# A change to a kernel

A Trainium2 kernel in raw Bass. Each change is traced through the code before it is run; then its result is given, and at the end why.

## The inputs

From the reference program:

~~~python
D_MODEL = 1024
BATCH = 1
SEQ = 256
DEPTH = 1
CHUNK = 64
Q_BLOCK = 128
A_HEADS = 8
A_HEAD_DIM = D_MODEL // 16
A_WIDTH = A_HEADS * A_HEAD_DIM
POOL_WINDOWS = (2, 4, 8, 16)
POOL_GROUPS = len(POOL_WINDOWS)
POOL_WIDTH = D_MODEL // 4
POOL_GROUP_DIM = POOL_WIDTH // POOL_GROUPS
CONV_WIDTH = D_MODEL // 4
CONV_K = 3
N_BRANCH = 3
MIX_WIDTH = A_WIDTH + POOL_WIDTH + CONV_WIDTH
D_FF = 4 * D_MODEL
RMS_EPS = 1e-6
NEG_INF = -1e30
IN_COLS = 3 * A_WIDTH + A_HEADS + POOL_WIDTH + 3 * CONV_WIDTH + N_BRANCH * D_MODEL
MIX_WIDTH_2 = D_MODEL
HEAD_DIM = 64
A_WIDTH_2 = D_MODEL // 4
B_WIDTH = D_MODEL // 2
C_WIDTH = D_MODEL // 4
A_HEADS_2 = A_WIDTH_2 // HEAD_DIM
B_HEADS = B_WIDTH // HEAD_DIM
C_GROUPS = C_WIDTH // HEAD_DIM
IN_COLS_2 = 2 * A_WIDTH_2 + 3 * B_WIDTH + 2 * C_WIDTH
CHUNK_2 = 128
MOBA_BLOCK = 256
MOBA_TOPK = 3
Q_BLK = 64
CONV_WIDTH_2 = 31
MEM_LEN = 256
X_HEADS = 4
X_HEAD_DIM = D_MODEL // X_HEADS
D_FF_2 = 4 * D_MODEL
EPS = 1e-6
def setup_inputs(seed=0):
    out = dict(first_inputs(seed))
    for name, value in second_inputs(seed + 1).items():
        if name != "x":
            out[name + "_2"] = value
    return out
def setup_inputs(seed=0):
    import zlib
    import numpy as np
    out = dict(_drawn_inputs(seed))
    spreads = {}
    factors = {'g_mix_post': 2.904,
     'g_ff_pre': 2.889,
     'g_ff_post': 3.222,
     'b_f': 64.0,
     'pool_scale': 2.904,
     'gate_ln_g_2': 14.076,
     'gate_ln_b_2': 35.165,
     'b_s_2': 25.903,
     'b_dw_2': 3.026,
     'conv_gn_b_2': 20.365,
     'conv_gn_g_2': 4.137,
     'post_ffn_g_2': 2.732}
    for name, (base, spread) in spreads.items():
        noise = np.random.default_rng([zlib.crc32(name.encode()), seed]).standard_normal(out[name].shape)
        drawn = base * np.exp(spread * noise) if base else spread * noise
        out[name] = __import__('jax').numpy.asarray(drawn.astype(out[name].dtype))
    for name, factor in factors.items():
        out[name] = (out[name] * factor).astype(out[name].dtype)
    return out
~~~

## The kernel

This version passes the check below. Parts that the changes do not touch are left out, as marked.

~~~python
from contextlib import ExitStack
import numpy as np
import concourse.bass as bass
import concourse.mybir as mybir
from concourse.alu_op_type import AluOpType as ALU
F32 = mybir.dt.float32
F32R = mybir.dt.float32r
ACT = mybir.ActivationFunctionType
AX = mybir.AxisListType
P = 128
D = 1024
S = 256
NT = S // P
KD = D // P
UK = 2
UN = 512
RING = 4
NEG = -1e30
EPS = 1e-6
NH, DH = 8, 64
# ... lines 21 to 23 left out
FF_STEPS = 8
FF_LEAD, FF_NEXT, FF_BANKS = (0,), (2, 6), (0, 2)
# ... lines 26 to 31 stand in the diff
ROWS = (("b_ada", 2), ("g_mix_post", 0), ("b_ada", 5), ("g_ff_post", 0))
SMALL_LOADS = 5
# ... lines 34 to 92 left out
    for c0 in (2048, 512, 1024):
# ... lines 94 to 102 left out
def ada_source(t, a):
    w = t["w_ada"][0]
    if a < ADA_FIRST:
        rows = w[bass.ds((a % RING) * UK * P, UK * P)]
# ... lines 107 to 110 left out
def as_f32(ap):
    return ap.bitcast(F32)
# ... lines 113 to 116 left out
class Count:
    def __init__(self, sem, base):
        self.sem, self.base = sem, base
    def at(self, n):
        return self.sem, self.base + n
class Shared:
    def __init__(self, new, names):
        self.sems, self.n = {name: new(name) for name in names}, dict.fromkeys(names, 0)
    def stage(self, name, per):
        base = self.n[name]
        self.n[name] += per
        return Count(self.sems[name], base)
# ... lines 129 to 139 left out
    def scaled(self, tt, n=0):
# ... lines 141 to 169 left out
class Signals:
    def __init__(self, new):
# ... lines 172 to 178 left out
        self.fl_in = new("forget_weights_in")
        self.x_in = [new("x_in0"), new("x_in1")]
        self.row_cols_in = new("row_columns_in")
        self.ada_turned, self.ada_part = new("ada_blocks_turned"), new("ada_part_sums")
# ... lines 183 to 193 stand in the diff
        self.xqt, self.ff2t = Turn(turns, False), Turn(turns, False, by_tile=True)
        posts = Shared(new, Post.NAMES)
# ... lines 196 to 201 left out
        self.att1, self.att2, self.cross = Attention(attentions), Attention(attentions), Attention(attentions)
        self.mem_keys_hi, self.mem_keys, self.mem_values = new("mem_keys_hi"), new("mem_keys"), new("mem_values")
        self.value_hi, self.value_lo, self.prob_lo = new("mem_value_hi"), new("mem_value_lo"), new("cross_prob_lo")
        self.x_turned, self.v_part, self.v_sum = new("x_turned_out"), new("v_part"), new("v_sum")
        self.mix_cols_ps, self.mix_cols = new("mix_cols_ps"), new("mix_cols")
# ... lines 207 to 213 stand in the diff
        self.conv_in, self.conv_tap = new("conv_in"), new("conv_tap")
        self.mixers_ps, self.mixers_hi, self.mixers_br = new("mixers_ps"), new("mixers_hi"), new("mixers_br")
# ... lines 216 to 236 left out
class Memory:
    def __init__(self, nc, ctx):
        def sb(name, shape, dt=F32):
            return ctx.enter_context(nc.sbuf_tensor(name, [P] + shape, dt))
# ... lines 241 to 243 left out
        with nc.sbuf_tensor("ada_ring", [P, 2, UK, UN], F32) as ada_raw, nc.sbuf_tensor("ada_acc", [P, 4, UN], F32) as acc:
# ... lines 245 to 248 left out
        with nc.sbuf_tensor("h_f32", [P, KD, S], F32) as h_f32:
# ... lines 250 to 255 left out
        with nc.sbuf_tensor("mem_k", [P, KD, S], F32) as mem_k:
            spare_k = mem_k[:, :, :]
        self.mem_k_hi = sb("mem_k_hi", [KD, S], F32R)
        with nc.sbuf_tensor("mem_v", [P, NT, D], F32) as mem_v:
            self.mem_v = mem_v[:, :, :]
        self.value_lo = sb("mem_v_lo", [NT, D], F32R)
        gates = self.gates = sb("gates", [3 * KD, S])
        with nc.sbuf_tensor("q_T", [P, 4, S], F32) as q_T, nc.sbuf_tensor("k_T", [P, 4, S], F32) as k_T:
# ... lines 264 to 266 left out
        self.v_tok = sb("v_tok", [NT, NH * DH])
        mix = self.mix = sb("mix", [KD, S])
        soft = sb("softmax", [2, 384])
        with nc.sbuf_tensor("prob_T", [P, 2, 512], F32) as prob_T:
            probT = prob_T[:, :, :]
        self.cross_pT_hi = sb("cross_prob_T_hi", [2, 512], F32R)
        self.rows = sb("post_rows", [2, D])
        with nc.sbuf_tensor("ada_blocks_turned", [P, D], F32) as ada_turned:
# ... lines 275 to 277 left out
        self.row_cols = sb("row_columns", [2, 2, BLOCK])
        self.fold = sb("block_fold", [P])
# ... lines 280 to 286 stand in the diff
        self.half = sb("minus_half", [KD])
        self.adacol = sb("ada_cols", [32])
        self.silu_c = sb("silu_c", [KD])
        stat = self.stat = sb("stat", [32])
# ... lines 291 to 304 stand in the diff
        self.banks = ctx.enter_context(nc.psum_tensor("bank", [P, 8, UN], F32))
        self.bank = [self.banks[:, b, :] for b in range(8)]
        def floats(a, b):
            return gates[:, a:b].rearrange("p a s -> p (a s)").rearrange("p (e c) -> p e c", e=2)
        def two_units(buf):
            return buf.rearrange("p a b -> p (a b)").rearrange("p (r k n) -> p r k n", k=UK, n=UN)
        spare = [two_units(spare_k), two_units(self.mem_v[:, :, :])]
        self.ada_raw = [ada_raw[:, 0], ada_raw[:, 1], spare[0][:, 0], spare[0][:, 1], spare[1][:, 0], spare[1][:, 1]]
        self.mem = mix[:, :, :].rearrange("p a s -> p (a s)").rearrange("p (a d) -> p a d", a=NT)
        self.norm = gates[:, 0:8].rearrange("p a s -> p (a s)").rearrange("p (a d) -> p a d", a=NT)
# ... lines 315 to 328 stand in the diff
        self.conv_y2, self.conv_sq = mix[:, 4:6], pair(mix, 6)
        self.u_T, self.vg = mix[:, 0:2], mix[:, 2:4]
        self.ya = gates[:, 18:20]
# ... lines 332 to 334 left out
        self.soft1 = [soft] * 4
# ... lines 336 to 338 left out
        self.cross_prob = [gates[:, a:a + 2] for a in (16, 18, 8, 10)]
# ... lines 340 to 363 left out
    def then(self, ins):
        self.mark(ins)
        self.wait()
def parts():
    return [(e, tt, c0, c1) for e in range(2) for tt, (c0, c1) in enumerate(CUTS)]
def sp_program(nc, t, out, m, s):
    sp = nc.sync
    units = unit_sources(t)
    def load(u):
        if u >= RING:
            sp.wait_ge(s.lo_done, u - (RING - 1))
        tall = MEM_KE <= u < FF1 or MEM_K1 <= u < GELU2
        sp.dma_start(m.tall(m.raw, u) if tall else m.raw[:, m.slot(u)], units[u]).then_inc(s.raw_in[m.slot(u)], DMA)
    def load_ada(a):
        slot = ada_slot(a)
        if ada_before(a) is not None:
            sp.wait_ge(s.ada_used, ada_before(a) + 1)
            if ada_before(a) == ADA_DIRECT[0]:
                sp.wait_ge(s.mix_cols_ps, 1)
        dst = m.ada_raw[slot]
        for i, src in enumerate(ada_source(t, a)):
            sp.dma_start(dst[:, :, i * S:i * S + S] if a < ADA_FIRST else dst.rearrange("p k n -> p (k n)"),
                         src).then_inc(s.ada_in[slot], DMA)
    for tt in range(NT):
        sp.dma_start(m.x[:, tt, :], t["x"][0][tt * P:tt * P + P, :]).then_inc(s.x_in[tt], DMA)
# ... lines 389 to 392 left out
    for q in range(1, RING):
# ... lines 394 to 400 left out
        load(u + 3)
        load_ada(a + 3)
# ... lines 403 to 408 stand in the diff
    for tt in range(NT):
        for n in range(2):
            cs = slice(n * UN, n * UN + UN)
            sp.wait_ge(*s.post_ff2.x.at(2 * tt + n + 1))
            sp.dma_start(out[0][tt * P:tt * P + P, cs], m.x[:, tt, cs]).then_inc(s.out_done, DMA)
    sp.wait_ge(s.out_done, 2 * NT * DMA)
def act_program(nc, t, m, s):
    act = nc.scalar
    own = Own(act, s.act_own)
    bank, cols, stat, mix, gates = m.bank, m.cols, m.stat, m.mix, m.gates
    def hi(u):
        if u >= UNITS:
            return
        act.wait_ge(s.raw_in[m.slot(u)], (u // RING + 1) * DMA)
        if u >= RING:
            act.wait_ge(s.used, u - (RING - 1))
        act.copy(m.hi[:, m.slot(u)], m.raw[:, m.slot(u)]).then_inc(s.hi_done, 1)
    def after(u):
        hi(u + RING)
    def square_sum(turn, tt, src, junk=m.junk):
        act.activation(junk, src[:, tt, :], ACT.Square, accum_out=stat[:, tt:tt + 1]).then_inc(turn.squares.sem, 1)
# ... lines 430 to 434 left out
    def gain_hi(turn, gain, dst, pairs=range(KD // 2), ps=m.chunk_ps, single=None):
        for b in pairs:
            act.wait_ge(*turn.turned.at(b + 1))
            for k in (2 * b, 2 * b + 1):
                if b == single and k % 2:
                    act.wait_ge(*turn.lo.at(k))
                act.activation(dst[:, k, :], ps(k), ACT.Copy, scale=gain[:, k:k + 1]).then_inc(turn.hi.sem, 1)
# ... lines 442 to 448 left out
        for dst, done in ((m.h_hi, turn.hi), (m.h_f32, turn.made)):
            act.activation(dst[:, k, :], src, ACT.Identity, bias=m.adacol[:, k:k + 1],
                           scale=m.adacol[:, 8 + k:9 + k]).then_inc(done.sem, 1)
    def take_half(u_end, b, dst, sem):
        act.wait_ge(s.used, u_end)
        act.copy(dst, bank[b][:, :]).then_inc(sem, 1)
    def take_hi(u_end, b0, dst, sem):
        act.wait_ge(s.used, u_end)
        for i in range(2):
            act.copy(pair(dst, 2 * i), bank[b0 + i][:, :]).then_inc(sem, 1)
    def take_values(u_end, b0, n):
        act.wait_ge(s.used, u_end)
        for i in range(2):
            act.copy(m.mem_v[:, i, n * UN:n * UN + UN], bank[b0 + i][:, :]).then_inc(s.mem_values, 1)
    def load_row(dst, name, sem, c0=0):
        act.dma_start(dst, t[name][0:1, c0:c0 + D].broadcast_to([P, D])).then_inc(sem, DMA)
# ... lines 465 to 471 left out
        for tt in range(NT):
# ... lines 473 to 476 left out
        for e, tt, c0, c1 in parts():
# ... lines 478 to 484 left out
        for e, tt, c0, c1 in parts():
# ... lines 486 to 488 left out
    def take_both(a, g, b, turned):
        act.wait_ge(*a.turned.at(g + 1))
        act.copy(turned, m.banks[:, b:b + 2, 0:384]).then_inc(a.probT.sem, 1)
    def attended_hi(a, g, b, tile, n=1):
        act.wait_ge(*a.out.at(g + 1))
        act.copy(m.br_hi[:, tile:tile + n].rearrange("p a s -> p (a s)"), bank[b][:, 0:n * S]).then_inc(a.br_hi.sem, 1)
    act.dma_start(cols[:, :], t["columns"]).then_inc(s.cols_in, DMA)
    act.wait_ge(s.cols_in, DMA)
    act.activation(m.silu_c[:, :], cols[:, 0:KD], ACT.Silu).then_inc(s.silu_ok, 1)
    for tt in range(NT):
        act.wait_ge(s.x_in[tt], DMA)
        square_sum(s.xm, tt, m.x)
    for tt in range(NT):
        scale_rows(s.xm, tt, m.x, m.norm)
    for b in (1, 2, 3):
        act.wait_ge(*s.xm.turned.at(b + 1))
        act.copy(pair(m.h_f32, 2 * b), bank[4 + b][:, :]).then_inc(s.x_turned, 1)
    hi(0)
    def affine_quarter(q):
        act.wait_ge(s.mix_cols, 2 * q + 2)
        act.wait_ge(s.x_turned, q)
        for k in (UK * q, UK * q + 1):
            affine(s.xm, k, m.h_f32[:, k, :])
# ... lines 512 to 515 left out
    for q in range(RING - 1):
# ... lines 517 to 521 left out
        act.copy(m.v_more[q - 1] if q else m.v_tok[:, 0, :], bank[4 if q else 7][:, :]).then_inc(s.v_part, 1)
        hi(u + 3)
# ... lines 524 to 542 stand in the diff
    act.activation(m.fl_exp, m.fl_exp, ACT.Ln, bias=1.0).then_inc(s.fl_ln, 1)
# ... lines 544 to 549 stand in the diff
        act.wait_ge(s.ada_used, a)
        act.wait_ge(s.mix_cols_ps, RING)
# ... lines 552 to 554 left out
    def attention1(step):
        for g, at in enumerate(ATT1_AT):
            if step == at + 1:
                exponentials(s.att1, g, m.soft1[g])
            if step == at + 2:
                normalize(s.att1, g, m.soft1[g])
            if step == at + 4:
                take_both(s.att1, g, 6, m.turned1[g])
# ... lines 563 to 571 left out
    for c in range(6):
        for j in range(RING):
# ... lines 574 to 595 left out
            if i == 13:
# ... lines 597 to 601 left out
                act.copy(m.br_hi[:, 6:8, :], m.conv_y1).then_inc(s.mixers_hi, 1)
                act.dma_start(m.mem, t["mem_2"][0].rearrange("(a p) d -> p a d", p=P)).then_inc(s.mem_in, DMA)
    def merged_hi(n):
        for i in range(2):
            act.wait_ge(s.merged_turned, 2 * n + i + 1)
            act.copy(two(m.h_hi, 4 * n + 2 * i), m.merged_ps(n, i)).then_inc(s.merged_hi, 1)
    for j in range(2 * RING):
        after(BRANCH + j)
        if j < NT:
            if j == 0:
                act.wait_ge(s.mem_in, DMA)
                act.wait_ge(*s.att1.scores.at(4))
# ... lines 614 to 642 left out
    act.copy(pair(m.mem_k_hi, 4), bank[2][:, :]).then_inc(s.mem_keys_hi, 1)
    load_row(m.rows[:, 0, :], "post_mix_g_2", s.post_mix_row_in)
    def feed_forward(f, post, beside=None):
        def hidden_hi(j, w2_end, tile0):
            if w2_end is not None:
                act.wait_ge(s.used, w2_end)
            for i in range(2):
                act.wait_ge(*f.squared.at(2 * j + i + 1))
                act.copy(pair(m.br_hi, tile0 + 2 * i), pair(m.hid, 2 * i)).then_inc(f.hi.sem, 1)
# ... lines 652 to 710 left out
    for tt in range(NT):
# ... lines 712 to 725 left out
    for u0, dst, sem, b0 in ((Q2, m.qT, s.q2_out, 2), (K2, m.kT, s.k2_out, 0)):
# ... lines 727 to 800 left out
        for tt in range(NT):
# ... lines 802 to 814 left out
        for tt in range(NT):
# ... lines 816 to 878 left out
def dve_program(nc, m, s):
    dve = nc.vector
    own = Own(dve, s.dve_own)
    bank, cols, stat, mix, gates = m.bank, m.cols, m.stat, m.mix, m.gates
# ... lines 883 to 889 left out
    def ada():
# ... lines 891 to 902 left out
        if k == 0:
            dve.wait_ge(s.ada_in[slot], loads * DMA)
# ... lines 905 to 933 left out
    def gain_lo(turn, gain, dst_hi, dst_lo, pairs=range(KD // 2), ps=m.chunk_ps, single=None):
# ... lines 935 to 940 left out
    def shifted(turn, gain, shift, k):
        if k % 2 == 0:
            dve.wait_ge(*turn.hi.at(k + 2))
        dve.tensor_scalar(m.h_f32[:, k, :], m.chunk_ps(k), gain[:, k:k + 1], shift[:, k:k + 1], ALU.mult,
                          ALU.add).then_inc(turn.made.sem, 1)
# ... lines 946 to 952 left out
    def take_half(u_end, b, dst, sem):
        dve.wait_ge(s.used, u_end)
        dve.tensor_copy(dst, bank[b][:, :]).then_inc(sem, 1)
    def take_lo(hi_done, b0, hi, dst, sem, n=0):
        for i in range(2):
            dve.wait_ge(hi_done, n + i + 1)
            dve.tensor_tensor(pair(dst, 2 * i), bank[b0 + i][:, :], as_f32(pair(hi, 2 * i)), ALU.subtract).then_inc(sem, 1)
    def keys_lo(n, k):
        dve.wait_ge(s.mem_keys_hi, n + 1)
        dve.tensor_tensor(pair(m.mem_k_lo, k), bank[2][:, :], as_f32(pair(m.mem_k_hi, k)), ALU.subtract).then_inc(s.mem_keys, 1)
# ... lines 963 to 968 left out
    def ada_sum(n):
        dve.wait_ge(s.ada_turned, n + 1)
        dve.tensor_reduce(m.ada_part[:, n, :], m.ada_turned[:, :].rearrange("p (j c) -> p j c", c=BLOCK), AX.X,
                          ALU.add).then_inc(s.ada_part, 1)
    def folded_columns(b, c0, at, b_at, gain=None):
        for a in range(P // BLOCK):
            rows = slice(a * BLOCK, a * BLOCK + BLOCK)
            src = bank[b][rows, c0:c0 + BLOCK].rearrange("p (k a) -> p k a", a=P // BLOCK)[:, :, a]
# ... lines 977 to 979 left out
        else:
            own.then(ins)
            dst = m.adacol[:, at:at + KD]
            dve.scalar_tensor_tensor(out=dst, in0=dst, scalar=1.0, in1=cols[:, gain:gain + KD], op0=ALU.add,
                                     op1=ALU.mult).then_inc(s.ff_cols, 1)
    def folded_row(b, n, i):
        dve.wait_ge(s.row_folded, i + 1)
        dve.wait_ge(s.row_cols_in, DMA)
        part = m.ada_part[:, n, :]
        dve.tensor_tensor(part, bank[b][:, 0:BLOCK], m.row_cols[:, i, 0, :], ALU.add).then_inc(s.gate_row, 1)
        dve.wait_ge(s.gate_row, 3 * i + 1)
        dve.tensor_tensor(part, part, m.row_cols[:, i, 1, :], ALU.mult).then_inc(s.gate_row, 1)
    def spread_row(n, i):
        dve.wait_ge(s.gate_row, 3 * i + 2)
        dve.transpose(m.rows[:, i, :].rearrange("p (j c) -> p j c", c=BLOCK),
                      m.ada_part[:, n, :].unsqueeze(2).to_broadcast([P, BLOCK, BLOCK])).then_inc(s.gate_row, 1)
    def post_scale(post, n, tt, b, row, factor=None):
# ... lines 997 to 1004 left out
    def post_add(post, tt, width):
        dve.wait_ge(*post.scaled.at(post.nth(1, tt)))
        dve.wait_ge(*post.rstd.at(tt + 1))
        for n in range(D // width):
            cs = slice(n * width, n * width + width)
            dve.scalar_tensor_tensor(out=m.x[:, tt, cs], in0=m.norm[:, tt, cs], scalar=stat[:, 28 + tt:29 + tt],
                                     in1=m.x[:, tt, cs], op0=ALU.mult, op1=ALU.add).then_inc(post.x.sem, 1)
    def take_scores(a, g, b0, b1, soft, forget):
        dve.wait_ge(*a.scores.at(g + 1))
        mx, negmx, _ = m.pair_stats(g)
        for e, tt, c0, c1 in parts():
# ... lines 1016 to 1024 stand in the diff
                                               op0=ALU.mult, op1=ALU.add)
        ins.then_inc(a.logits.sem, 1)
        dve.wait_ge(*a.logits.at(g + 1))
        for e, tt, c0, c1 in parts():
            i = 2 * e + tt
            ins = dve.tensor_reduce(mx[:, i:i + 1], soft[:, e, c0:c1], AX.X, ALU.max)
# ... lines 1031 to 1036 left out
    def attended_lo(a, g, b, tile, n=1):
        dve.wait_ge(*a.br_hi.at(g + 1))
        flat = slice(tile, tile + n)
        dve.tensor_tensor(m.br_lo[:, flat].rearrange("p a s -> p (a s)"), bank[b][:, 0:n * S],
                          as_f32(m.br_hi[:, flat].rearrange("p a s -> p (a s)")), ALU.subtract).then_inc(a.br.sem, 1)
    def split_to_branch(src, tile, n, done):
        ks = slice(tile, tile + n)
        own.then(dve.tensor_copy(m.br_hi[:, ks, :], src))
        dve.tensor_tensor(m.br_lo[:, ks, :], src, as_f32(m.br_hi[:, ks, :]), ALU.subtract).then_inc(done, 1)
    dve.wait_ge(s.cols_in, DMA)
    dve.wait_ge(s.silu_ok, 1)
    def first_columns(chunk, b, done_ps, done):
# ... lines 1049 to 1051 left out
        dve.tensor_tensor(both_rows(m.adacol, 0), bank[b][:, 0:2 * P:P], both_rows(cols, B_ADA), ALU.add).then_inc(done, 1)
        dve.wait_ge(done, 1)
        scale = m.adacol[:, 8 + chunk:9 + chunk]
        dve.scalar_tensor_tensor(out=scale, in0=scale, scalar=1.0, in1=cols[:, G_MIX + chunk:G_MIX + chunk + 1],
                                 op0=ALU.add, op1=ALU.mult).then_inc(done, 1)
    def norm_columns(q, b):
# ... lines 1058 to 1060 left out
        dve.tensor_tensor(quarter(m.adacol, 0), bank[b][:, 0:4].rearrange("p (a b) -> p a b", b=2),
                          quarter(cols, B_ADA), ALU.add).then_inc(s.mix_cols, 1)
        dve.wait_ge(s.mix_cols, 2 * q + 1)
        scale = m.adacol[:, 8 + 2 * q:10 + 2 * q]
        dve.scalar_tensor_tensor(out=scale, in0=scale, scalar=1.0, in1=cols[:, G_MIX + 2 * q:G_MIX + 2 * q + 2],
                                 op0=ALU.add, op1=ALU.mult).then_inc(s.mix_cols, 1)
    def add_values(q):
# ... lines 1068 to 1073 left out
        dve.tensor_tensor(v, v, m.v_more[q - 1] if q < RING - 1 else bank[4][:, :], ALU.add).then_inc(s.v_sum, 1)
# ... lines 1075 to 1078 left out
    dve.tensor_tensor(m.lo[:, 0, 0, :], m.raw[:, 0, 0, :], as_f32(m.hi[:, 0, 0, :]), ALU.subtract).then_inc(s.lo_first, 1)
    first_columns(1, 0, s.mix_cols_ps, s.mix_cols)
    dve.tensor_tensor(m.lo[:, 0, 1, :], m.raw[:, 0, 1, :], as_f32(m.hi[:, 0, 1, :]), ALU.subtract).then_inc(s.lo_done, 1)
# ... lines 1082 to 1086 left out
    for q in range(RING - 1):
# ... lines 1088 to 1098 left out
            if q < RING - 2:
                ada()
# ... lines 1101 to 1114 stand in the diff
    dve.tensor_copy(m.v_tok[:, 1, :], bank[5][:, :]).then_inc(s.v_sum, 1)
    after(11)
    after(12)
# ... lines 1118 to 1124 stand in the diff
    dve.wait_ge(s.fl_sum, 2)
    dve.tensor_tensor(m.fl_z, m.fl_z, bank[4][rows, 0:S], ALU.add).then_inc(s.fl_sum, 1)
    dve.wait_ge(s.fl_sum, 3)
# ... lines 1128 to 1131 left out
    take_half(16, 7, pair(mix, 2), s.mixA_out)
    dve.wait_ge(s.fl_ln, 1)
# ... lines 1134 to 1143 stand in the diff
            dve.wait_ge(s.cum_ps, 1)
# ... lines 1145 to 1153 stand in the diff
    def attended1(step):
        for g, at in enumerate(ATT1_AT):
            if step == at + 5:
                attended_lo(s.att1, g, 6, g)
# ... lines 1158 to 1190 left out
    for n in range(2):
        for br, (units, banks) in enumerate(zip(((0, 1), (2,), (3,)), BRANCH_BANKS[n])):
            for j in units:
                u = BRANCH + RING * n + j
                if j == units[-1]:
# ... lines 1196 to 1201 left out
                    for i in range(2 if br else 0):
# ... lines 1203 to 1206 left out
                        dve.tensor_tensor(acc, acc, pair(gates, KD * br + 4 * n + 2 * i),
                                          ALU.add).then_inc(s.merged_sum if br == 2 else s.merged_two, 1)
# ... lines 1209 to 1251 left out
    dve.wait_ge(s.small_in, SMALL_LOADS * DMA)
    for tile in range(2):
        row = m.bs_row[:, tile, :]
        ins = dve.scalar_tensor_tensor(out=row, in0=bank[3][:, tile * P:tile * P + P],
                                       scalar=cols[:, C_LNB + tile:C_LNB + tile + 1], in1=row, op0=ALU.mult, op1=ALU.add)
# ... lines 1257 to 1338 left out
    for tt in range(NT):
# ... lines 1340 to 1376 left out
        for tt in range(NT):
# ... lines 1378 to 1460 left out
    for tt in range(NT):
# ... lines 1462 to 1471 left out
        for tt in range(NT):
# ... lines 1473 to 1480 left out
        for tt in range(NT):
# ... lines 1482 to 1524 left out
    dve.wait_ge(s.post_x_row_in, DMA)
# ... lines 1526 to 1528 left out
    def tile_low(tt, chunks):
        dve.wait_ge(s.tile_hi, KD * tt + chunks[-1] + 1)
        tok = slice(tt * P, tt * P + P)
        for k in chunks:
            dve.scalar_tensor_tensor(out=m.h_lo[:, k, tok], in0=m.tile_ps(tt, k), scalar=cols[:, G_FF2 + k:G_FF2 + k + 1],
                                     in1=as_f32(m.h_hi[:, k, tok]), op0=ALU.mult, op1=ALU.subtract).then_inc(s.tile_lo, 1)
    for tt in range(NT):
# ... lines 1536 to 1548 left out
    dve.wait_ge(s.post_ff_row_in, DMA)
    feed_forward(s.ff2, s.post_ff2, m.rows[:, 0, :], UN)
def pool_program(nc, t, m, s):
    pool = nc.gpsimd
    own = Own(pool, s.pool_own)
    stat, mix, gates, cols = m.stat, m.mix, m.gates, m.cols
    def then_sem(ins, sem, n):
        ins.then_inc(sem, 1)
        pool.wait_ge(sem, n)
# ... lines 1558 to 1562 left out
        ins = rstd(stat[:, tt:tt + 1], stat[:, 2 + tt:3 + tt], stat[:, 4 + tt:5 + tt], D)
# ... lines 1564 to 1566 left out
        for tt in range(NT):
# ... lines 1568 to 1572 left out
    def post_half(post, tt, c=1.0 / D):
# ... lines 1574 to 1576 left out
    def post_rstd(post, tt, c=1.0 / D):
        pool.wait_ge(*post.squares.at(post.nth(1, tt)))
        dst = stat[:, 28 + tt:29 + tt]
        own.then(pool.tensor_scalar(stat[:, 26 + tt:27 + tt], stat[:, 21 + 2 * tt:22 + 2 * tt], c,
                                    stat[:, 24 + tt:25 + tt], ALU.mult, ALU.add))
        ins = pool.tensor_tensor(dst, stat[:, 26 + tt:27 + tt], m.half[:, 0:1], ALU.pow)
# ... lines 1583 to 1585 left out
        for tt in range(NT):
            post_half(post, tt)
        for tt in range(NT):
            post_rstd(post, tt)
    own.then(pool.memset(m.ident[:, :], 0.0))
    then_sem(pool.affine_select(out=m.ident[:, :], in_=m.ident[:, :], compare_op=ALU.not_equal, fill=1.0, base=0,
                                pattern=[[-1, P]], channel_multiplier=1), s.ident_ok, 1)
    own.then(pool.memset(m.half[:, :], -0.5))
    then_sem(pool.memset(m.ones[:, :], 1.0), s.ones_ok, 1)
# ... lines 1595 to 1609 stand in the diff
    for a in (2, 3):
# ... lines 1611 to 1618 stand in the diff
    own.then(pool.memset(m.wpool[:, :, :], 0.0))
    own.then(pool.iota(m.cnt16[:, 2, :], pattern=[[1, 16]], base=1, channel_multiplier=0,
                       allow_small_or_imprecise_dtypes=True))
    for g, w in enumerate(WINDOWS):
# ... lines 1623 to 1625 left out
    then_sem(pool.memset(m.pad_u[:, :, :], 0.0), s.consts_ok, 1)
    pool.wait_ge(s.used, 3 * RING - 1)
# ... lines 1628 to 1635 stand in the diff
        c = 64 * (g % 2)
        pool.dma_start(m.wpool[c:c + 64, g // 2, c:c + 64], t["w_pool"][0][g]).then_inc(s.wpool_in, DMA)
    pool.wait_ge(s.fl_ps, 1)
    load_small(m.ws_T[:, :, :], t["w_s_T"])
# ... lines 1640 to 1645 stand in the diff
    for tile in range(2):
        own.then(pool.memset(m.win_a[:, 0:padw], 0.0))
        own.then(pool.memset(m.win_b[:, 0:padw], 0.0))
        own.then(pool.tensor_copy(m.pad_u[:, tile, padw:padw + S], mix[:, tile, :]))
        src = m.pad_u[:, tile, 0:padw + S]
        bufs = (m.win_a, m.win_b)
        for step in range(2 * tile + 2):
            shift = 2 ** step
            rows = slice(64, P) if step == 2 * tile + 1 else slice(0, P)
            dst = bufs[step % 2]
            own.then(pool.tensor_tensor(dst[rows, shift:padw + S], src[rows, shift:padw + S],
                                        src[rows, 0:padw + S - shift], ALU.add))
            if step == 2 * tile:
                low = dst
            src = dst
        for rows, buf in ((slice(0, 64), low), (slice(64, P), src)):
            own.then(pool.tensor_tensor(m.pooled[rows, tile, :], buf[rows, padw:padw + S], m.rcount[rows, tile, :],
                                        ALU.mult))
            ins = pool.tensor_tensor(m.pooled[rows, tile, :], m.pooled[rows, tile, :], mix[rows, tile, :], ALU.subtract)
            if tile == 1 and buf is src:
# ... lines 1666 to 1671 stand in the diff
             s.conv_in, 1)
    y = m.conv_y1
    for k in range(1, TAPS3):
        pool.wait_ge(s.conv_tap, k + 1)
        own.then(pool.tensor_tensor(y, y, m.conv_taps[k], ALU.add))
    then_sem(pool.tensor_tensor(y, y, mix[:, 4:6, :], ALU.mult), s.conv_ok, 1)
    norm_rows(s.mem)
    for tt in range(NT):
        post_half(s.post1, tt)
    for tt in range(NT):
        post_rstd(s.post1, tt)
        norm_tile(s.ff1t, tt)
    then_sem(pool.memset(m.pad_u[:, :, 0:TAPS31 - 1], 0.0), s.pad_zero, 1)
# ... lines 1685 to 1688 left out
    then_sem(rstd(var, m.gate_stat[:, 4:6], m.gate_stat[:, 6:8], 1), s.gate_rstd, 1)
    pool.wait_ge(s.conv_var, 1)
    then_sem(rstd(stat[:, 8:16], stat[:, 8:16], stat[:, 16:24], 1), s.conv_rstd, 1)
    post_rstds(s.post2)
    norm_both(s.xqt)
    then_sem(pool.tensor_scalar(m.r_logit, m.r_token, 1.0 / 16, 1.0, ALU.mult, ALU.mult), s.r_logit, 1)
    for tt in range(NT):
# ... lines 1696 to 1698 left out
    then_sem(pool.tensor_tensor(m.r2, m.r_token, m.r_token, ALU.mult), s.r2_ok, 1)
    own.then(pool.tensor_tensor(m.r4, m.r2, m.r2, ALU.mult))
    own.then(pool.tensor_scalar(m.r4, m.r4, 1.0 / D, 1.0, ALU.mult, ALU.mult))
    for tt in range(NT):
        post_half(s.post_ff2, tt, m.r4[:, tt:tt + 1])
        post_rstd(s.post_ff2, tt, m.r4[:, tt:tt + 1])
def pe_program(nc, m, s):
    pe = nc.tensor
    bank, mix = m.bank, m.mix
# ... lines 1708 to 1716 left out
    def lead_features(u, k0, x_hi, x_lo, banks, first, last, turn):
        pe.wait_ge(s.lo_done, u + 1)
        slot = m.slot(u)
        for k in range(UK):
            pe.wait_ge(*turn.hi.at(k0 + k + 1))
            for f in range(4):
                fc = slice(f * P, f * P + P)
                out = bank[banks[f // 2]][:, (f % 2) * S:(f % 2) * S + S]
                pe.matmul(out, m.hi[:, slot, k, fc], x_hi[:, k0 + k, :], start=first and k == 0 and f % 2 == 0, stop=False,
                          skip_group_check=True)
# ... lines 1727 to 1734 left out
    def lead_tokens(u, k0, x_hi, x_lo, outs, first, last, turn, claims):
        pe.wait_ge(s.hi_done, u + 1)
        slot = m.slot(u)
        for k in range(UK):
            pe.wait_ge(*turn.hi.at(k0 + k + 1))
            for tt in reversed(range(NT)):
# ... lines 1741 to 1743 left out
                pe.matmul(outs[tt], x_hi[:, k0 + k, tok], m.hi[:, slot, k, :], start=first[tt] and k == 0, stop=False,
                          skip_group_check=True)
            pe.wait_ge(*((s.lo_first, 1) if u == k == 0 else (s.lo_done, u + 1)))
            for tt in reversed(range(NT)):
                tok = slice(tt * P, tt * P + P)
                pe.matmul(outs[tt], x_hi[:, k0 + k, tok], m.lo[:, slot, k, :], start=False, stop=False,
                          skip_group_check=True)
# ... lines 1751 to 1772 left out
    def unit_features(u, k0, x_hi, x_lo, banks, first, last, tiles=4, beside=None):
# ... lines 1774 to 1827 left out
    def transposes(turn, src, tt, chunks, ps=m.chunk_ps):
# ... lines 1829 to 1832 left out
    def turn_normed(turn, ahead=None):
        claim(4, 5, 6, 7)
        for tt in range(NT):
# ... lines 1836 to 1843 left out
        for tt in range(NT):
# ... lines 1845 to 1857 left out
    def memory_slab(u, n, b0, after=None, beside=None):
# ... lines 1859 to 1872 left out
    pe.wait_ge(s.ident_ok, 1)
    pe.wait_ge(s.ones_ok, 1)
    pe.wait_ge(s.x_in[0], DMA)
# ... lines 1876 to 1890 left out
                norm_columns(q, 4)
        return beside
# ... lines 1893 to 1899 stand in the diff
        mm.then_inc(s.fl_ps, 1)
        free[4] = s.fl_sum, 3
    def cumulative():
        claim(6)
        pe.wait_ge(s.cum_rows, 1)
        for tt in range(NT):
            ins = pe.transpose(bank[6][:, tt * NH:tt * NH + NH], m.cum_rows[0:NH, tt * P:tt * P + P], m.ident[0:NH, 0:NH])
        ins.then_inc(s.cum_ps, 1)
        free[6] = s.cum_out, 1
    def first_sums(b, chunk, w, rhs, first, last):
        for i in range(2):
            c = (2 * i + chunk) * P
            mm = pe.matmul(bank[b][:, i * P:i * P + P], w[:, c:c + P], rhs, start=first and i == 0, stop=last,
                           skip_group_check=True)
# ... lines 1914 to 1916 left out
    pe.wait_ge(s.silu_ok, 1)
    pe.wait_ge(s.ada_in[a], 2 * DMA)
# ... lines 1919 to 1942 left out
                free[0] = free[1] = s.q_out, 2
# ... lines 1944 to 1966 stand in the diff
        for e in range(2):
            for c in range(0, 3 * P, P):
                ins = pe.transpose(bank[banks[e]][:, c:c + P], soft[:, e, c:c + P], m.ident[:, :])
        ins.then_inc(a.turned.sem, 1)
        free[banks[0]] = free[banks[1]] = a.probT.at(g + 1)
    def attend(a, g, b, turned):
        claim(b)
        pe.wait_ge(*a.probT.at(g + 1))
        for e in range(2):
            vc = slice((2 * g + e) * DH, (2 * g + e) * DH + DH)
# ... lines 1977 to 1983 left out
    def beside1(step):
        here = ATT1_AT.index(step) if step in ATT1_AT else None
        turn = ATT1_AT.index(step - 5) if step - 5 in ATT1_AT else None
        turned = ATT1_AT.index(step - 6) if step - 6 in ATT1_AT else None
        if here is None and turn is None and turned is None:
            return None
        def beside(i):
            if turned is not None and i == (1 if turned == 2 else 0):
                if turned == 0:
                    pe.wait_ge(s.v_sum, 4)
                attend(s.att1, turned, 6, m.turned1[turned])
            if i == 1 and turn is not None:
                turn_prob(s.att1, turn, (6, 7), m.soft1[turn])
            if here is None:
                return
            if i == 0:
                claim(4, 5)
# ... lines 2001 to 2011 stand in the diff
            claim(FOLD_BANK)
            pe.wait_ge(s.consts_ok, 1)
# ... lines 2014 to 2029 left out
    for c in range(6):
        b0 = 2 * ((c + 1) % 2)
        claim(b0, b0 + 1)
        for j in range(RING):
# ... lines 2034 to 2037 left out
            if i == 13:
                claim(7)
                pe.wait_ge(s.pooled, 1)
                pe.wait_ge(s.wpool_in, 4 * DMA)
# ... lines 2042 to 2059 left out
    for n in range(2):
        for br, (units, banks) in enumerate(zip(((0, 1), (2,), (3,)), BRANCH_BANKS[n])):
            claim(*banks)
            if n == 0 and br == 0:
                pe.wait_ge(*s.att1.br.at(4))
# ... lines 2065 to 2090 left out
    for tt in range(NT):
# ... lines 2092 to 2099 left out
    for n, tt in BY_HALF:
# ... lines 2101 to 2107 left out
    def first_slab_by_tile(u0, turn):
        def product(tt, k, x, w, start=False, stop=False):
            return pe.matmul(bank[tt][:, :], x[:, k, tt * P:tt * P + P], w[:, m.slot(u0 + k // UK), k % UK, :], start=start,
                             stop=stop, skip_group_check=True)
        def rounded(tt, chunks, w):
            pe.wait_ge(s.hi_done if w is m.hi else s.lo_done, u0 + chunks[0] // UK + 1)
# ... lines 2114 to 2199 left out
        for n, tt in BY_HALF:
# ... lines 2201 to 2257 left out
    def gate_mix():
# ... lines 2259 to 2261 left out
        for h in range(4):
            for tt in range(NT):
                c0 = (h // 2) * S + tt * P
# ... lines 2265 to 2353 left out
    def cross_scores(h):
# ... lines 2355 to 2358 left out
        for tt in range(NT):
# ... lines 2360 to 2364 left out
        mm.then_inc(s.cross.scores.sem, 1)
        free[b] = s.cross.exp.at(h + 1)
    def cross_turn(h):
        claim(6)
        pe.wait_ge(*s.cross.prob.at(h + 1))
        for kt in range(NT):
            for tt in range(NT):
                c0 = kt * S + tt * P
# ... lines 2373 to 2420 left out
    def turn_tile(tt, n):
        pe.wait_ge(*s.post_x.x.at(2 * tt + n + 1))
        for k in range(4 * n, 4 * n + 4):
            ins = pe.transpose(m.tile_ps(tt, k), m.x[:, tt, k * P:k * P + P], m.ident[:, :])
        ins.then_inc(s.tile_turned, 1)
    for tt in range(NT):
        for i, (n, k) in list(enumerate(XO_ORDER))[XO_AHEAD:]:
# ... lines 2428 to 2435 left out
                mm.then_inc(s.post_x.ahead.sem, 1)
    for n, tt in BY_HALF:
# ... lines 2438 to 2443 stand in the diff
        sp_program(nc, t, out, m, s)
        act_program(nc, t, m, s)
# ... lines 2446 to 2448 left out
_INS = ["x", "c", "w_ada", "b_ada", "g_mix_pre", "g_mix_post", "g_ff_pre", "g_ff_post", "w_in", "b_f", "w_pool",
# ... lines 2450 to 2475 left out
~~~

## The check

Each version is built for the chip and then run in the instruction-level simulator with its race detector on. The run must end, and the outputs must be finite and agree with the reference within bounds. A version can fail by a data race, a semaphore race, a deadlock, NaN or inf, wrong values, a read of memory that it has not written, or a refusal by the build. The simulator fills memory that was never written with NaN and refuses most reads of bytes that still belong to an earlier tile.

## Change 1, to the kernel above

~~~diff
--- before.py
+++ after.py
@@ -26,6 +26,7 @@
 CUTS = ((0, P), (P, P + S))
 DMA = 16
 FL_LO = 32
+KEYS_AFTER = 22
 BLOCK = 32
 FOLD_BANK = 7
 GATE_M, FF_SHIFT, FF_SCALE, GATE_F = range(4)
@@ -183,11 +184,11 @@
         self.post_mix_row_in, self.post_x_row_in, self.post_ff_row_in = (
             new("post_mix_row_in"), new("post_x_row_in"), new("post_ff_row_in"))
         self.out_done = new("out_done")
-        self.ident_ok, self.mask_ok, self.dist_ok, self.consts_ok, self.wsT_ok, self.pad_zero = (
-            new("ident_ok"), new("mask_ok"), new("dist_ok"), new("consts_ok"), new("wsT_ok"), new("pad_zero"))
+        self.ident_ok, self.dist_ok, self.consts_ok, self.wsT_ok, self.pad_zero = (
+            new("ident_ok"), new("dist_ok"), new("consts_ok"), new("wsT_ok"), new("pad_zero"))
         self.lo_first, self.first_cols_ps, self.first_cols = new("lo_first"), new("first_cols_ps"), new("first_cols")
         self.ones_ok = new("ones_ok")
-        self.silu_ok, self.pick_ok, self.rcount_ok = new("silu_ok"), new("pick_ok"), new("rcount_ok")
+        self.silu_ok, self.rcount_ok = new("silu_ok"), new("rcount_ok")
         turns = Shared(new, Turn.NAMES)
         self.xm, self.mem = Turn(turns, True, made=KD), Turn(turns, True)
         self.ff1t, self.in2t = Turn(turns, True, halves=(1, 2), made=KD), Turn(turns, True)
@@ -207,7 +208,8 @@
         self.q_out, self.k_out = new("q_out"), new("k_out")
         self.fl_split, self.fl_ps, self.fl_sum, self.fl_neg, self.fl_ln, self.cum_rows = (
             new("w_fl_split"), new("fl_ps"), new("fl_sum"), new("fl_neg"), new("fl_ln"), new("cum_rows"))
-        self.cum_ps, self.cum_out, self.key_sums = new("cum_ps"), new("cum_out"), new("cum_by_keys")
+        self.cum_ps, self.cum_out = new("cum_ps"), new("cum_out")
+        self.keys_out, self.keys_in, self.keys_masked = new("key_sums_out"), new("key_sums_in"), new("key_sums_masked")
         self.row_folded, self.gate_row = new("row_folded"), new("gate_rows_made")
         self.mixA_out, self.mixB_out = new("mixA_out"), new("mixB_out")
         self.pooled, self.conv_ok = new("pooled"), new("conv_ok")
@@ -280,7 +282,6 @@
         self.pad_u = sb("pad_u", [2, 30 + S])
         self.ident = sb("ident", [P])
         self.ones = sb("ones", [P])
-        self.mask = sb("mask", [S])
         self.dist = sb("neg_dist", [S])
         self.blockmean = sb("block_mean", [P])
         self.cols = sb("vector_columns", [N_COLS])
@@ -291,14 +292,11 @@
         att = self.att = sb("softmax_stats", [48])
         self.stats6 = sb("bn_stats", [2, 6])
         self.w_fl = sb("w_fl", [KD, NH])
-        self.key_sums = sb("cum_by_keys", [S], F32R)
-        self.low_rows = sb("minus_one_in_low_rows", [1])
-        self.pick = sb("head_picker", [NH], F32R)
         self.cum8 = sb("cum_log_f_8", [NT, NH])
         self.bf_col = sb("b_f_column", [1])
         self.rcount = sb("pool_rcount", [2, S])
         self.wpool = sb("w_pool_blocks", [2, P])
-        with nc.sbuf_tensor("w_fl_parts", [P, KD, FL_LO + 2 * NH], F32R) as fl_parts:
+        with nc.sbuf_tensor("w_fl_parts", [P, KD, FL_LO + NH], F32R) as fl_parts:
             self.fl_parts = fl_parts[:, :, :]
         self.ws_T = sb("w_s_T", [4, P])
         self.bs_row = sb("b_s_rows", [2, P])
@@ -315,14 +313,14 @@
         self.junk = gates[:, 20:24].rearrange("p a s -> p (a s)")
         self.win_a = gates[:, 12:14].rearrange("p a s -> p (a s)")
         self.win_b = gates[:, 14:16].rearrange("p a s -> p (a s)")
-        rows = slice(0, 2 * NH)
+        rows = slice(0, NH)
         self.fl_exp, self.fl_z, self.fl_part, self.fl_relu = (gates[rows, a, :] for a in (16, 21, 22, 23))
         self.cum_plain, self.cum_rows = self.fl_part, self.fl_z
-        self.key_round = gates[:, 17, :].bitcast(F32R)
         self.pooled = gates[:, 18:20]
         self.conv_y1 = gates[:, 16:18]
         self.conv_taps = [gates[:, 16:18], gates[:, 12:14], gates[:, 14:16]]
         self.cnt16 = att[:, :].rearrange("p (a w) -> p a w", w=16)
+        self.key_sums = self.rows[:, 1, :].rearrange("p (h c) -> p h c", c=P), self.h_f32
         self.r_token = stat[:, 4:6]
         self.v_more = [pair(gates, 8), pair(gates, 10)]
         self.hid = self.h_f32[:, 0:4]
@@ -403,6 +401,9 @@
         load(u + 4)
     for u in range(ADA_FIRST - RING + 1, UNITS):
         load(u)
+        if u == KEYS_AFTER:
+            sp.wait_ge(s.keys_out, DMA)
+            sp.dma_start(m.key_sums[1], t["key_sums"].unsqueeze(0).broadcast_to([P, NH, S])).then_inc(s.keys_in, DMA)
         for a in range(ADA_FIRST, ADA_UNITS):
             if ada_at(a) == u + 1:
                 load_ada(a)
@@ -524,19 +525,16 @@
         hi(u + 4)
         affine_quarter(q + 1)
         hi(u + 5)
-    fl_twice = m.w_fl[:, :, :].unsqueeze(2).to_broadcast([P, KD, 2, NH])
-    def fl_pairs(c):
-        return m.fl_parts[:, :, c:c + 2 * NH].rearrange("p k (a h) -> p k a h", a=2)
     act.wait_ge(s.consts_ok, 1)
-    act.wait_ge(s.fl_in, 3 * DMA)
-    act.copy(fl_pairs(0), fl_twice).then_inc(s.fl_split, 1)
+    act.wait_ge(s.fl_in, 2 * DMA)
+    act.copy(m.fl_parts[:, :, 0:NH], m.w_fl[:, :, :]).then_inc(s.fl_split, 1)
     for u in range(10, 13):
         after(u)
     take_half(14, 0, pair(m.qT, 0), s.q_out)
     after(13)
     take_half(15, 2, pair(m.kT, 0), s.k_out)
     act.wait_ge(s.fl_ps, 1)
-    act.copy(m.fl_part, bank[4][FL_LO:FL_LO + 2 * NH, 0:S]).then_inc(s.fl_sum, 1)
+    act.copy(m.fl_part, bank[4][FL_LO:FL_LO + NH, 0:S]).then_inc(s.fl_sum, 1)
     after(14)
     act.wait_ge(s.fl_neg, 1)
     own.then(act.activation(m.fl_exp, m.fl_exp, ACT.Exp))
@@ -544,6 +542,8 @@
     take_half(16, 6, pair(mix, 0), s.mixA_out)
     act.dma_start(m.row_cols[:, :, :, :], t["row_columns"]).then_inc(s.row_cols_in, DMA)
     after(15)
+    act.wait_ge(s.cum_rows, 1)
+    act.dma_start(t["key_sums"], m.cum_rows).then_inc(s.keys_out, DMA)
     def ada_begin():
         a = ADA_FIRST
         act.wait_ge(s.ada_in[ada_slot(a)], ada_loads(a) * DMA)
@@ -1016,9 +1016,9 @@
             src = bank[b1 if e else b0][:, c0:c1]
             keys = slice(P, S) if tt == 0 else slice(0, S)
             if forget:
-                ins = dve.scalar_tensor_tensor(out=soft[:, e, c0:c1], in0=src,
-                                               scalar=m.cum8[:, tt, 2 * g + e:2 * g + e + 1], in1=m.mask[:, keys],
-                                               op0=ALU.add, op1=ALU.add)
+                head = 2 * g + e
+                ins = dve.scalar_tensor_tensor(out=soft[:, e, c0:c1], in0=src, scalar=m.cum8[:, tt, head:head + 1],
+                                               in1=m.key_sums[tt][:, head, :], op0=ALU.add, op1=ALU.add)
             else:
                 slope = 2.0 ** (-8.0 * (2 * g + e + 1) / NH)
                 ins = dve.scalar_tensor_tensor(out=soft[:, e, c0:c1], in0=m.dist[:, keys], scalar=8.0 * slope, in1=src,
@@ -1101,14 +1101,10 @@
         lo(u + 5)
     dve.wait_ge(s.consts_ok, 1)
     dve.wait_ge(s.ident_ok, 1)
-    dve.tensor_tensor(m.pick[0:2 * NH, :], m.ident[0:2 * NH, 0:NH], m.ident[0:2 * NH, NH:2 * NH],
-                      ALU.add).then_inc(s.pick_ok, 1)
     dve.reciprocal(m.rcount[:, :, 0:16], m.cnt16[:, 0:2, :]).then_inc(s.rcount_ok, 1)
     after(10)
     dve.wait_ge(s.fl_split, 1)
-    dve.tensor_tensor(m.fl_parts[:, :, FL_LO:FL_LO + 2 * NH].rearrange("p k (a h) -> p k a h", a=2),
-                      m.w_fl[:, :, :].unsqueeze(2).to_broadcast([P, KD, 2, NH]),
-                      as_f32(m.fl_parts[:, :, 0:2 * NH]).rearrange("p k (a h) -> p k a h", a=2),
+    dve.tensor_tensor(m.fl_parts[:, :, FL_LO:FL_LO + NH], m.w_fl[:, :, :], as_f32(m.fl_parts[:, :, 0:NH]),
                       ALU.subtract).then_inc(s.fl_split, 1)
     for q in (1, 2, 3):
         add_values(q)
@@ -1118,7 +1114,7 @@
     take_half(14, 1, pair(m.qT, 2), s.q_out)
     after(13)
     take_half(15, 3, pair(m.kT, 2), s.k_out)
-    rows = slice(0, 2 * NH)
+    rows = slice(0, NH)
     dve.wait_ge(s.fl_sum, 1)
     dve.scalar_tensor_tensor(out=m.fl_z, in0=bank[4][rows, S:2 * S], scalar=m.bf_col[rows, :], in1=m.fl_part, op0=ALU.add,
                              op1=ALU.add).then_inc(s.fl_sum, 1)
@@ -1134,10 +1130,6 @@
     dve.wait_ge(s.fl_neg, 2)
     own.then(dve.tensor_tensor_scan(m.cum_plain, m.fl_relu, m.fl_exp, 0.0, ALU.add, ALU.add))
     dve.tensor_scalar(m.cum_rows, m.cum_plain, 8.0, None, ALU.mult).then_inc(s.cum_rows, 1)
-    dve.wait_ge(s.cum_rows, 1)
-    own.then(dve.tensor_copy(m.key_round[rows, :], m.cum_rows))
-    dve.scalar_tensor_tensor(out=m.key_sums[rows, :], in0=as_f32(m.key_round[rows, :]), scalar=m.low_rows[rows, :],
-                             in1=m.cum_rows, op0=ALU.mult, op1=ALU.add).then_inc(s.key_sums, 1)
     after(15)
     def attention1(step):
         if step == 1:
@@ -1145,9 +1137,9 @@
             dve.tensor_scalar(m.cum8[:, :, :].rearrange("p a h -> p (a h)"), bank[6][:, 0:2 * NH], -1.0, None,
                               ALU.mult).then_inc(s.cum_out, 1)
             dve.wait_ge(s.cum_out, 1)
-            dve.wait_ge(s.mask_ok, 1)
         for g, at in enumerate(ATT1_AT):
             if step == at:
+                dve.wait_ge(s.keys_masked, 2)
                 take_scores(s.att1, g, 4, 5, m.soft1[g], True)
             if step == at + 2:
                 reciprocals(s.att1, g)
@@ -1595,15 +1587,10 @@
     norm_rows(s.xm)
     def load_small(dst, src):
         pool.dma_start(dst, src).then_inc(s.small_in, DMA)
-    own.then(pool.memset(m.mask[:, :], 0.0))
-    then_sem(pool.affine_select(out=m.mask[:, :], in_=m.mask[:, :], compare_op=ALU.is_ge, fill=8 * NEG, base=P,
-                                pattern=[[-1, S]], channel_multiplier=1), s.mask_ok, 1)
     own.then(pool.iota(m.dist[:, :], pattern=[[1, S]], base=-P, channel_multiplier=-1,
                        allow_small_or_imprecise_dtypes=True))
     then_sem(pool.affine_select(out=m.dist[:, :], in_=m.dist[:, :], compare_op=ALU.is_ge, fill=NEG, base=P,
                                 pattern=[[-1, S]], channel_multiplier=1), s.dist_ok, 1)
-    own.then(pool.memset(as_f32(m.pick[:, :]), 0.0))
-    own.then(pool.memset(as_f32(m.key_sums[:, :]), 0.0))
     own.then(pool.memset(as_f32(m.fl_parts), 0.0))
     block = m.fold[:, 0:BLOCK]
     own.then(pool.tensor_tensor(block, m.ident[:, 0:BLOCK], m.ident[:, BLOCK:2 * BLOCK], ALU.add))
@@ -1611,8 +1598,6 @@
         own.then(pool.tensor_tensor(block, block, m.ident[:, a * BLOCK:a * BLOCK + BLOCK], ALU.add))
     for a in (1, 2, 3):
         own.then(pool.tensor_copy(m.fold[:, a * BLOCK:a * BLOCK + BLOCK], block))
-    own.then(pool.memset(m.low_rows[:, :], -1.0))
-    own.then(pool.memset(m.low_rows[0:NH, :], 0.0))
     own.then(pool.memset(m.blockmean[:, :], 0.0))
     own.then(pool.memset(m.blockmean[0:64, 0:64], 1.0 / 64))
     own.then(pool.memset(m.blockmean[64:128, 64:128], 1.0 / 64))
@@ -1628,8 +1613,7 @@
     fl_at = 3 * NH * DH
     pool.dma_start(m.w_fl[:, :, :], t["w_in"][0][:, fl_at:fl_at + NH].rearrange("(k p) n -> p k n",
                                                                                 p=P)).then_inc(s.fl_in, DMA)
-    for i in range(2):
-        pool.dma_start(m.bf_col[i * NH:i * NH + NH, :], t["b_f"][0:1, :].rearrange("o h -> h o")).then_inc(s.fl_in, DMA)
+    pool.dma_start(m.bf_col[0:NH, :], t["b_f"][0:1, :].rearrange("o h -> h o")).then_inc(s.fl_in, DMA)
     for h in range(4):
         load_small(m.bs_row[64 * (h % 2):64 * (h % 2) + 64, h // 2, :], t["b_s_2"][0][h:h + 1, :].broadcast_to([64, P]))
     for g in range(4):
@@ -1640,6 +1624,11 @@
     pool.wait_ge(s.small_in, SMALL_LOADS * DMA)
     then_sem(pool.affine_select(out=m.ws_T[:, :, :], in_=m.ws_T[:, :, :], compare_op=ALU.is_ge, fill=0.0, base=0,
                                 pattern=[[0, 4], [1, P]], channel_multiplier=-1), s.wsT_ok, 1)
+    def mask_keys():
+        pool.wait_ge(s.keys_in, DMA)
+        for i, dst in enumerate((m.key_sums[0], m.key_sums[1][:, :, P:S])):
+            then_sem(pool.affine_select(out=dst, in_=m.key_sums[1][:, :, i * P:i * P + P], compare_op=ALU.is_ge, fill=8 * NEG,
+                                        base=0, pattern=[[0, NH], [-1, P]], channel_multiplier=1), s.keys_masked, i + 1)
     pool.wait_ge(s.mixA_out, 2)
     pool.wait_ge(s.rcount_ok, 1)
     padw = 16
@@ -1666,6 +1655,8 @@
                 then_sem(ins, s.pooled, 1)
             else:
                 own.then(ins)
+            if tile == 0 and buf is low:
+                mask_keys()
     pool.wait_ge(s.mixB_out, 2)
     own.then(pool.memset(m.pad_u[:, :, 0:TAPS3 - 1], 0.0))
     then_sem(pool.tensor_tensor(m.pad_u[:, :, TAPS3 - 1:TAPS3 - 1 + S], mix[:, 6:8, :], mix[:, 2:4, :], ALU.mult),
@@ -1893,7 +1884,7 @@
     def forget_logits():
         claim(4)
         pe.wait_ge(s.fl_split, 2)
-        rows = slice(0, FL_LO + 2 * NH)
+        rows = slice(0, FL_LO + NH)
         for k in range(KD):
             mm = pe.matmul(bank[4][rows, :], m.fl_parts[:, k, :], m.h_both[:, k].rearrange("p a s -> p (a s)"),
                            start=k == 0, stop=k == KD - 1)
@@ -1944,23 +1935,13 @@
     free[5] = s.v_sum, 4
     free[2] = free[3] = s.k_out, 2
     free[6] = free[7] = s.mixA_out, 2
-    def scores(a, g, banks, forget=False):
+    def scores(a, g, banks):
         for e, tt, c0, c1 in parts():
             rows = slice(64 * e, 64 * e + 64)
             mm = pe.matmul(bank[banks[e]][:, c0:c1], m.qT[rows, g, tt * P:tt * P + P], m.kT[rows, g, 0:c1 - c0],
-                           start=tt == 0, stop=not forget, skip_group_check=True)
-        if not forget:
-            scored(a, g, banks, mm)
-    def scored(a, g, banks, mm):
+                           start=tt == 0, stop=True, skip_group_check=True)
         mm.then_inc(a.scores.sem, 1)
         free[banks[0]] = free[banks[1]] = a.logits.at(g + 1)
-    def add_sums(a, g, banks, i):
-        e, tt, c0, c1 = parts()[i]
-        head = 2 * g + e
-        mm = pe.matmul(bank[banks[e]][:, c0:c1], m.pick[:, head:head + 1].to_broadcast([P, P]),
-                       m.key_sums[:, 0:c1 - c0], start=False, stop=True, skip_group_check=True)
-        if i == 3:
-            scored(a, g, banks, mm)
     def turn_prob(a, g, banks, soft):
         claim(*banks)
         pe.wait_ge(*a.prob.at(g + 1))
@@ -2001,11 +1982,7 @@
                 if here == 0:
                     pe.wait_ge(s.q_out, 2)
                     pe.wait_ge(s.k_out, 2)
-                    pe.wait_ge(s.key_sums, 1)
-                    pe.wait_ge(s.pick_ok, 1)
-                scores(s.att1, here, (4, 5), True)
-            if i < 4:
-                add_sums(s.att1, here, (4, 5), i)
+                scores(s.att1, here, (4, 5))
         return beside
     def fold_gate(i):
         if i == 0:
@@ -2438,6 +2415,7 @@
         free[2 * n + tt] = s.post_x.scaled.at(s.post_x.nth(n, tt))
     feed_forward(s.ff2, s.ff2t, s.post_ff2, turn=turn_tile)
 def build(nc, t, out):
+    t["key_sums"] = nc.dram_tensor("key_sums_out", (NH, S), F32, kind="Internal").ap()
     with ExitStack() as ctx:
         s = Signals(lambda name: ctx.enter_context(nc.semaphore(name)))
         m = Memory(nc, ctx)
~~~

### Trace

1. Hunks in diff order.
- A constant `KEYS_AFTER = 22` appears.
- Semaphores `mask_ok`, `pick_ok` and `key_sums` go. `keys_out`, `keys_in` and `keys_masked` come, so the count stays level.
- Tiles `mask`, `key_sums`, `low_rows` and `pick` go. `w_fl_parts` narrows from 48 to 40 columns per k.
- The `fl_*` row views become 8 partitions, and `key_round` goes.
- `m.key_sums` becomes a pair: `rows[:, 1, :]` viewed as [P, 8, 128], and `h_f32` [P, 8, 256].
- SP: after load 22 it waits `keys_out`, then loads a DRAM broadcast into `h_f32`.
- ACT: one copy into `fl_parts`, a `fl_in` wait of 2*DMA, and a store of `cum_rows` to DRAM.
- DVE: `in1` of the forget logits, the pick and rounding instructions removed, a `keys_masked` wait.
- Pool: constants removed, one `bf_col` load, `mask_keys` inside the pooling loop.
- PE: `scores` without `add_sums`; forget matmul on 40 columns.
- `build`: an internal DRAM tensor (8, 256).

2. Forget weights. `fl_in` receives `w_fl` (16) and one `bf_col` load (16), total 32, which is the new wait. ACT fills columns 0:8 and DVE columns 32:40 after `fl_split` 1. Columns 8:32 are zeroed by `pool.memset(as_f32(m.fl_parts), 0.0)` before `consts_ok`, for which ACT waits. The matmul writes `bank[4][0:40]` from a 40-column stationary operand. ACT reads partitions 32:40 and DVE reads 0:8, all written. This closes with matching counts.

3. Are 8 rows enough everywhere? The scan produces `cum_plain` on 0:8, `cum_rows` is 8 times it, and PE turns `m.cum_rows[0:NH, ...]`, exactly 8 rows. The second eight rows fed only the removed rounding pair. The removed DVE `wait_ge(s.cum_rows, 1)` protected only those removed reads; ACT and PE each keep their own wait.

4. DRAM path. ACT does `act.wait_ge(s.cum_rows, 1)` and then `act.dma_start(t["key_sums"], m.cum_rows).then_inc(s.keys_out, DMA)`. SP waits `keys_out` at 16, then loads into `m.key_sums[1]`. The Trainium skill says a dependent DMA is ordered only by waiting on the first one's full completion semaphore, and that is done here. One DMA uses each semaphore, so 16 has one meaning. Shapes: [8, 256] out; [128, 8, 256] in, with the repeat only on the source. The name "key_sums_out" serves a semaphore and a tensor. "ada_blocks_turned" already does both, so the namespaces are evidently separate.

5. Can the store's source, `gates[0:8, 21]`, be overwritten while the DMA reads it? Later gate values fill those tiles. The store's completion leads to SP, `keys_in`, Pool, `keys_masked` and DVE's first `take_scores`, then `logits`, which lead on to ACT's exponentials. The last gate chunk, c=5, holds tiles 20 to 23. The lines of its writers are left out, but DVE and ACT both lie behind the first attention group by then if that group starts early in the 24 steps. No printed line places a writer earlier.

6. Is `h_f32` free when the broadcast lands? Its printed first use is ACT's affine output and DVE's low parts in the opening units. DVE's `cum_rows` and ACT's store both follow these in program order. The store waits for the scan, and SP waits for the store. PE reads `h_both` for the logits, not `h_f32`. Could `h_f32` share bytes with `h_lo`, which the gate units still need? `m.hid = self.h_f32[:, 0:4]` is rewritten in every feed-forward step while the low half of the input stays in use, so these four tiles must be separate from it. For them the same reasoning excludes `br_lo`, into which `hid` is split two tile groups at a time. The allocation lines of `h_lo` and `br_lo` are left out; the printed uses close the suspicion for tiles 0:4.

7. Is `rows[:, 1, :]` free? Its printed writer is `spread_row(n, 1)`, on DVE, for the feed-forward gate row, the last of the four ada chunks. Its call is left out. DVE issues it itself and `take_scores` waits for its own `logits` after reading the keys, so with the call after the last `take_scores` there is no conflict. An earlier call would spoil tile 0's keys. No printed line shows one, so this remains a small risk.

8. Mask arithmetic. `pattern=[[0, NH], [-1, P]], channel_multiplier=1, base=0` keeps p - j >= 0 for every head. i=0 copies keys 0:128 into `key_sums[0]`, used for `tt=0` with c0:c1 = 0:128. i=1 masks keys 128:256 in place, used for `tt=1` with 128:384, 256 wide. Query p+128 against key j+128 is again p >= j, and keys 0:128 are all visible to it. The old mask gave the same set. All operands are in SBUF, legal for Pool.

9. Values. The logit is score + `cum8` + key sum. `cum8` is -8 times the query's sum and the key sum is +8 times the key's. The previous version gave the same total through a rounded row plus its residual. Masked keys now hold -8e30 rather than key sum minus 8e30, finite either way. In fp32 the added terms are of the same size as before, so no new loss of accuracy is seen. DVE's two tensor inputs are one PSUM bank slice and one SBUF slice, so the limit of one PSUM tensor input holds.

10. Pool loop. For tile 0, step 0 sets `low = win_a` and step 1 sets `src = win_b`. The test `tile == 0 and buf is low` is true once, on the first pair, so `keys_masked` reaches exactly 2. For tile 1 it is never true. `then_sem` waits after each select. The i=0 select reads 0:128 and the i=1 select rewrites 128:256, so they do not overlap.

11. PE scores. For `tt=0` the start flag clears the bank's bits. `tt=1` without it writes other columns, whose bits are clear, hence overwrites. The second head uses the other bank. The increment rides on the last matmul, and matmuls complete in order, so `scores` at g+1 covers all four. `free` is then set to `logits.at(g + 1)`, as before. The removed waits covered only the removed operands.

12. Deadlock? `load(22)` waits `lo_done` 19, that is low parts through unit 18, which come from the DVE work before or around the scan. SP then needs `keys_out`, which needs `cum_rows`, which needs `fl_ln` from ACT. ACT issues `fl_ln` before its own `cum_rows` wait. Nothing there needs unit 23. Pool reaches `mask_keys` after `mixA_out` 2 and `rcount_ok`; both come before the attention steps on ACT and DVE. DVE then waits `keys_masked`. Could SP be held before unit 22 by an ada load awaiting DVE beyond that wait? `ada_at` and `ATT1_AT` are left out. The printed lines show `cum8` at step 1, and no cycle is visible.

13. Removed names. No printed line still reads `mask`, `pick`, `low_rows`, `key_round` or their semaphores, and `keys` is still used in the `else` branch. `self.rows` is allocated before the new pair is formed. `self.h_f32` is already indexed by `self.hid` beside it.

14. Weighing. The riskiest new access is the broadcast written over `h_f32`; it closes through `sp.wait_ge(s.keys_out, DMA)` before and `dve.wait_ge(s.keys_masked, 2)` after. Left over are a hang through an unseen ada load order and the unseen place of `spread_row`. No printed line leads to a failure, so the forecast is a pass.

Verdict before the run: it passes the check (chance of passing: 77 in 100).

### Result

The version failed with a data race.

~~~text
RaceCondition: Single-core race (core 0)
WRITE(softmax) without proper synchronization with prior op READ(softmax) which is PE instruction #572, but this WRITE is only synchronized with PE instructions through #568.
Prior Instruction I-4571 :  PE Matmult wait:S[prob]>=1 out=[dt.float32@bank_set+3072:[[4096, 128], [1, 128]]] in=[dt.float32@ident_set:[[128, 128], [1, 128]], dt.float32@softmax_set:[[768, 128], [1, 128]]] start_tensor_calc=True stop_tensor_calc=True is_transpose=True tile_size=(128, 128) tile_position=(0, 0) 
Current Instruction I-2268 : DVE TensorScalarPtr wait:S[scores]>=2 out=[dt.float32@softmax_set:[[768, 128], [1, 128]]] in=[dt.float32@bank_set+2048:[[4096, 128], [1, 128]], dt.float32@cum_log_f_8_set+2:[[16, 128], [1, 1]], dt.float32@post_rows_set+1280:[[2048, 128], [1, 128]]] op0=AluOpType.add reverse0=False op1=AluOpType.add reverse1=False apply_transpose=False is_tensor_scalar_addr=False is_scalar_tensor_tensor=True is_tensor_tensor_scan=False negate_second_output=False 
~~~

## Trying a fix

DVE writes the softmax tile for group 1 after `scores` reaches 2, which orders it only behind PE #568, while PE #572, the first transpose of group 0, still reads it. `m.soft1` is `[soft] * 4`, one buffer. Formerly `scored` ran from `add_sums` at `i == 3`, behind `turn_prob` at `i == 1`, so the scores count also covered the preceding group's transposes. The change puts `mm.then_inc(a.scores.sem, 1)` back in `scores`, called at `i == 0`, ahead of `turn_prob`. With this one buffer, a repair must order each forget group's write behind the previous group's turn. `turned` already counts that: after group g-1 it stands at g. DVE can wait for it in `take_scores`, which serves all later groups and leaves the PE order and the other attentions alone.

~~~diff
--- before.py
+++ after.py
@@ -1012,4 +1012,6 @@
     def take_scores(a, g, b0, b1, soft, forget):
         dve.wait_ge(*a.scores.at(g + 1))
+        if forget and g:
+            dve.wait_ge(*a.turned.at(g))
         mx, negmx, _ = m.pair_stats(g)
         for e, tt, c0, c1 in parts():
~~~

The wait covers every transpose of group g-1, since `turned` is raised by the last one. It should add no cycle: the old `scores` increment at `i == 3` already lay behind the same `turn_prob`, so DVE waited for it before. The statistics that ACT read for group g-1 lie in columns of their own, so group g does not overwrite them. What remains is a second fault hidden by this one, most likely in the reuse of `rows[:, 1, :]` by a `spread_row` call in left-out lines. Chance of passing: 82 in 100.

The patched version passed the check.

The run confirms that the added wait removes the race and that DVE waiting for `turned` closes no cycle. The patched version was not run on a chip. The patch cures the fault: group g's logits now wait for the last transpose of group g-1, while PE still issues the scores at `i == 0`. It gives up no part of the change. A second buffer in place of `[soft] * 4` might be another place to mend, at a cost in SBUF. No run tested it, and whether two buffers suffice without the wait depends on `ATT1_AT`, which is left out.

## Why change 1 failed

The deciding rule comes from the message and the code's waits: a write over a shared buffer needs an order behind the other engine's reads. Before the change only the late `scores` increment gave it for groups 1 and 2. The Trainium skill says matmuls complete in program order, and a transpose is a matmul. On a chip the engines are unsynchronized, so without the wait PE could transpose group 1's logits instead of group 0's probabilities (not run).

The trace in hindsight. Step 11 stopped short. It rightly says "`free` is then set to `logits.at(g + 1)`, as before. The removed waits covered only the removed operands." It checked banks and operands, but assumed that moving the `scores` increment mattered to nothing else, and no step asked what protects `softmax`. Step 14's "No printed line leads to a failure" is therefore false.

`ATT1_AT` is left out, but the overlap can be reasoned out. `cum8` appears at step 1, the last `attend` is six steps after its scores, and the attention steps run from 0 to 27. The first scores stand at step 5 and the last at step 21, so the three gaps total 16 and one is at most 5. Then the next group's scores stand in the same step as a turn that reads `softmax`, or in an earlier one.

Step 6 also misnames the printed first use of `h_f32`: `act.copy(pair(m.h_f32, 2 * b), bank[4 + b][:, :])` comes before the affine output, which does not change that step's conclusion. Step 3 says that ACT and PE "each keep their own wait" for `cum_rows`, but ACT's wait is one that the change adds; this too changes no conclusion. The trace named no second fault; its leftover risks in steps 7 and 12 did not show, since the patched version keeps those lines and passes.

To carry over. When a change moves a semaphore increment earlier on an engine, list every instruction it used to follow and no longer does. Check which of them read a buffer that the waiter, or work ordered only through it, overwrites, and which write a buffer that it touches. For each, see whether another wait still gives the order, especially for a buffer reused by successive groups.
